# A change to a kernel

A Trainium2 kernel in raw Bass. Each change is traced through the code before it is run; then its result is given, and at the end why.

## The inputs

From the reference program:

~~~python
D_MODEL = 1024
BATCH = 1
SEQ = 256
DEPTH = 2
N_A_LAYERS = DEPTH // 2
N_B_LAYERS = DEPTH - N_A_LAYERS
D_RNN = D_MODEL
LRU_BLOCKS = 4
LRU_BLOCK_W = D_RNN // LRU_BLOCKS
CONV_W = 4
LRU_C = 8.0
N_HEADS = 8
HEAD_DIM = D_MODEL // N_HEADS
ROT_DIM = HEAD_DIM // 4
ROPE_THETA = 500000.0
MOBA_BLOCK = 256
MOBA_TOPK = 3
Q_CHUNK = 64
N_EXPERTS = 64
N_GROUPS = 8
TOPK_GROUPS = 4
TOPK_EXPERTS = 8
D_EXPERT = 256
D_SHARED = 256
ROUTED_SCALE = 2.5
MOE_ROW_BLOCK = 256
PLE_DIM = 256
DN_ALPHA = (2 * DEPTH) ** 0.25
DN_BETA = (8 * DEPTH) ** -0.25
LN_EPS = 1e-5
kernel_name = 'yoco_rglru_moba_moe_deepnorm'
~~~

The reference program's inputs, by name, type and shape:

~~~text
x: float32 [1, 256, 1024]
p: float32 [2, 1, 256, 256]
ln_g: float32 [2, 2, 1024]
ln_b: float32 [2, 2, 1024]
a_w_in: float32 [1, 1024, 2048]
a_b_in: float32 [1, 2048]
a_conv_w: float32 [1, 4, 1024]
a_conv_b: float32 [1, 1024]
a_gate_a_w: float32 [1, 4, 256, 256]
a_gate_a_b: float32 [1, 4, 256]
a_gate_i_w: float32 [1, 4, 256, 256]
a_gate_i_b: float32 [1, 4, 256]
a_lambda: float32 [1, 1024]
a_w_out: float32 [1, 1024, 1024]
kv_ln_g: float32 [1024]
kv_ln_b: float32 [1024]
w_kv: float32 [1024, 2048]
b_w_q: float32 [1, 1024, 1024]
b_w_o: float32 [1, 1024, 1024]
router_w: float32 [2, 1024, 64]
router_b: float32 [2, 64]
exp_w_gate: float32 [2, 64, 1024, 256]
exp_w_up: float32 [2, 64, 1024, 256]
exp_w_down: float32 [2, 64, 256, 1024]
sh_w_gate: float32 [2, 1024, 256]
sh_w_up: float32 [2, 1024, 256]
sh_w_down: float32 [2, 256, 1024]
ple_w: float32 [2, 256, 1024]
ple_gate_w: float32 [2, 1024, 1024]
~~~

## The kernel

This version passes the check below. Parts that the changes do not touch are left out, as marked.

~~~python
from contextlib import ExitStack
import numpy as np
import concourse.bass as bass
from concourse import mybir
F32 = mybir.dt.float32
F32R = mybir.dt.float32r
BF16 = mybir.dt.bfloat16
I32 = mybir.dt.int32
ALU = mybir.AluOpType
ACT = mybir.ActivationFunctionType
AX_X = mybir.AxisListType.X
P = 128
D = 1024
KC = D // P
T = 256
TC = T // P
HALF = 512
NH, DH = 8, 128
# ... lines 19 to 22 left out
DE = 256
# ... lines 24 to 26 left out
LAYERS = 2
ALPHA = float((2 * LAYERS) ** 0.25)
LN_EPS = 1e-5
KV_NORM = 2
# ... lines 31 to 33 left out
NJ = T // CAP
OVER = 32
NCOL = NJ * NE + 1
NOBLK = NJ * NE
# ... lines 38 to 46 left out
IN_GROUP = [g for g in range(GROUPS) for _ in range(SIZES[g])]
# ... lines 48 to 61 left out
def rest_counts():
    counts, table = [0] * 4, {}
    for q in range(0, NE, 2):
        if q >= TAIL or IN_GROUP[q] in HALVED:
# ... lines 66 to 78 stand in the diff
TABLE = 4 + OVER + 8
NITER_MIN = 1
NITER_MAX = 1 + OVER // 4
AWAY = 1000.0
UNIT = 2048
NUNITS = 18
# ... lines 85 to 99 left out
def build(nc, xt_d, x_d, pt_d, cst_d, cstb_d, chan_d, rows_d, tab_d, win_d, gates_d, wout_d, shared_d,
          router_d, experts_d, ple_d, pgate_d, wkv_d, wq_d, wo_d, out_d):
    ctx = ExitStack()
    with ctx:
# ... lines 104 to 108 left out
        z = sb("z", [P, TC, D])
        lnp = sb("lnp", [P, 2, D])
        R = sb("scratch", [P, 3, KC, T])
        z_at, lnp_at, scratch_at = (base + i * TC * D * 4 for i in range(3))
        def split(name, shape, offset):
            return nc.alloc_sbuf_tensor_at(name, shape, F32R, offset=offset)
        x_res = sb("x_res", [P, TC, D])
        R2 = sb("scratch2", [P, R2_SIZE])
        xres_at, scratch2_at = base + 3 * TC * D * 4 + KC * T * 4 * 2, base + 4 * TC * D * 4 + KC * T * 4 * 2
        W = sb("weights", [P, NUNITS, UNIT])
        xT = sb("xT", [P, KC, T])
# ... lines 120 to 126 left out
        mv = sb("mv", [P, TC, 2])
        lnv = sb("lnv", [P, TC, 4])
# ... lines 129 to 137 left out
        flat = R[:, :, :, :].rearrange("p a k t -> p (a k t)")
        at = [0]
# ... lines 140 to 155 left out
        ohT = cut_split("onehot_T", [P, T])
        y_hi = split("y_hi", [P, D], xres_at)
        y_lo = split("y_lo", [P, D], xres_at + D * 4)
        wslot = sb("slot_weight", [P, 1])
        routw = flat[:, 4 * D:5 * D].rearrange("p (k e) -> p k e", k=KC)
        rt = flat[:, 5 * D:6 * D].rearrange("p (a c e) -> p a c e", a=8, c=TC)
        shT = flat[:, 4 * D + 2 * P:4 * D + 2 * P + TC * DE].rearrange("p (f c s) -> p f c s", f=FC, c=TC)
# ... lines 163 to 181 left out
        mwT = flat[:, 4 * D:4 * D + 2 * P]
# ... lines 183 to 185 left out
        oT = xT
        tokm = z
        ropet = R2[:, 12 * P:12 * P + 8 * ROT].rearrange("p (a h d) -> p a h d", a=2, h=4)
        prob = R2[:, 0:6 * P].rearrange("p (b n) -> p b n", b=2)
        prT = z[:, :, :].rearrange("p c n -> p (c n)")[:, 0:4 * 3 * P].rearrange("p (b n) -> p b n", b=4)
# ... lines 191 to 196 stand in the diff
        iota = cst[:, C_IOTA:C_IOTA + CAP]
        small = sem("small_loaded")
        x_in = sem("x_loaded")
# ... lines 200 to 203 left out
        out_s = sem("out_stored")
        names = {}
        def S(name):
            if name not in names:
                names[name] = sem(name)
            return names[name]
        loaded_at, loads_of = {}, [0] * NUNITS
        def planned(name, u):
            loads_of[u] += 16
            loaded_at[name] = (u, loads_of[u])
            return u
        def E(s):
            if s == 5:
                return flat
            u = 15 if s == 6 else 3 * s
            return W[:, u:u + 3, :].rearrange("p a n -> p (a n)")
        loaded_at["win0"] = (0, 0)
# ... lines 221 to 227 left out
        def planned_after(L):
            planned(f"ple_{L}", 3)
            for i in range(4):
                planned(f"pg{i}_{L}", 4 + i)
            planned(f"ln2_{L}", 11)
        def planned_shared(L):
            for i in range(3):
                planned(f"sh{i}_{L}", 3 * SHARED_SLOT + i)
# ... lines 236 to 239 left out
        for name, u in (("wk3", 12), ("wq0", 13), ("wq1", 14), ("wq2", 0), ("wq3", 1), ("wv0", 2), ("wv1", 15), ("wv2", 16),
                        ("wv3", 17)):
# ... lines 242 to 246 left out
        def unit(name):
            return W[:, loaded_at[name][0], :]
        def kmajor(name):
            return unit(name).rearrange("p (k n) -> p k n", k=2)
        def arrived(eng, name):
            u, n = loaded_at[name]
            eng.wait_ge(unit_sem[u], n)
# ... lines 254 to 259 stand in the diff
                sums_at[stage, what] = len(sums_at) + 1
# ... lines 261 to 267 stand in the diff
            return W[:, u, :].rearrange("p (k n) -> p k n", k=4)
        def half(h):
            return slice(h * HALF, h * HALF + HALF)
        def own(c):
            return slice(c * P, c * P + P)
# ... lines 273 to 278 left out
        def _(sp):
            def load(name, src):
                sp.dma_start(unit(name), src).then_inc(unit_sem[loaded_at[name][0]], 16)
            def gate_up(L, p, src):
                sp.dma_start(E(SLOT_OF[p])[:, 0:GU], src[:, 0:GU]).then_inc(S(f"gu{p // 2 % 4}_loaded_{L}"), 16)
            def gate_up_part(L, p, src, part, k0, k1):
                ks = slice(k0 * 2 * DE, k1 * 2 * DE)
                sp.dma_start(E(SLOT_OF[p])[:, ks], src[:, ks]).then_inc(S(f"{GATE_UP[part]}{p // 2 % 4}_loaded_{L}"), 16)
            def down(L, p, src):
                sp.dma_start(E(SLOT_OF[p])[:, GU:EXPERT], src[:, GU:EXPERT]).then_inc(S(f"down{p // 2 % 4}_loaded_{L}"), 16)
# ... lines 289 to 298 left out
            sp.dma_start(xT[:, 4:6, :], xt_d[:, 4:6, :]).then_inc(S("xT2_loaded"), 16)
            first_weights(2)
            for i in range(1, 4):
                load(f"win{i}", win_d[i])
# ... lines 303 to 310 left out
            sp.dma_start(x_res[:, :, :], x_d).then_inc(x_in, 16)
# ... lines 312 to 317 left out
            sp.wait_ge(S("sums"), sums_at["mix0", "t2"])
            sp.wait_ge(S("mix_mm"), 2)
            expert(0, 0)
            def expert_loop(L):
# ... lines 322 to 375 left out
                load(f"ple_{L}", ple_d[L])
                load(f"ln2_{L}", rows_d[(4 * L + 2) * D:(4 * L + 4) * D].rearrange("(a l) -> a l", a=1).broadcast_to([P, 2 * D]))
                for i in range(4):
                    load(f"pg{i}_{L}", pgate_d[L, i])
# ... lines 380 to 382 left out
            for i in range(3):
                load(f"sh{i}_0", shared_d[0, i])
# ... lines 385 to 387 left out
            for i in range(3):
                load(f"wk{i}", wkv_d[0, i])
            last = sp.value_load(tab[0:1, 0, 0, TABLE - 2:TABLE - 1], min_val=NITER_MIN - 1, max_val=NITER_MAX - 1)
            sp.wait_ge(S("down_mm_0"), last * 4 + (2 * GROUPS + 2))
            load("wk3", wkv_d[0, 3])
            load("wq0", wq_d[0])
            load("wq1", wq_d[1])
            load("wq2", wq_d[2])
# ... lines 396 to 405 stand in the diff
            sp.wait_ge(S("x2_out"), TC * 2)
            expert(1, 2)
            sp.wait_ge(S("q_mm"), TC * 2)
            for i in range(3):
                load(f"sh{i}_1", shared_d[1, i])
# ... lines 411 to 413 left out
            sp.wait_ge(S("value_mm"), NH)
            gate_up(1, 4, experts_d[1, 4])
            sp.wait_ge(S("mix_mm"), 2 * MIX)
# ... lines 417 to 428 stand in the diff
            def mm(out, lhsT, rhs, first, last, shared_bank=False):
                return nc.tensor.matmul(out, lhsT, rhs, start=first, stop=last, skip_group_check=shared_bank)
            def bank(b, n=HALF):
                return PS[:, b, 0:n]
            pe.wait_ge(S("pads0"), 1)
            for _ in range(5):
                mm(bank(0, T), z[:, 0, 0:P], z[:, 0, 0:T], True, True)
            for b in range(KC):
                if b == 1:
                    pe.wait_ge(S("win0_2_loaded"), 16)
                elif b and b % 2 == 0:
                    arrived(pe, f"win{b // 2}")
# ... lines 441 to 443 left out
                for k in range(KC):
                    if b == 0 and k % 2 == 0:
                        pe.wait_ge(S(f"xT{k // 2}_loaded"), 16)
                    if b == 0 and k % 4 == 0:
                        pe.wait_ge(S(f"win0_{k // 4}_loaded"), 16)
                    m = mm(bank(4 + b % 4, T), w[:, b % 2, k, :], xT[:, k, :], k == 0, k == KC - 1)
                m.then_inc(S("xb_mm"), 1)
            def gates(b):
                if b == 0:
                    arrived(pe, "gates0")
                    arrived(pe, "gates1")
# ... lines 455 to 458 left out
                for g in range(2):
                    w = unit(f"gates{g}").rearrange("p (n c d) -> p n c d", n=4, c=2)
                    for cc in range(2):
                        m = mm(PS[:, b % 4, g * T:g * T + T], w[:, n, cc, dc * P:dc * P + P],
                               xc[:, 2 * n + cc, :], cc == 0, cc == 1)
                m.then_inc(S("gate_mm"), 1)
            def y_block(b):
                if b % 2 == 0:
                    arrived(pe, f"win{4 + b // 2}")
# ... lines 468 to 472 left out
                for k in range(KC):
                    m = mm(bank(4 + b % 4, T), w[:, b % 2, k, :], xT[:, k, :], k == 0, k == KC - 1)
# ... lines 475 to 480 left out
            def product(L, b, lhs, weight):
                for k in range(4):
                    m = mm(bank(b), lhs[:, k, :], weight[:, k, :], k == 0, k == 3)
                m.then_inc(S("mix_mm"), 1)
            def mix(L):
                A, C, B, E = (mix_bank(L, c, h) for c in range(TC) for h in range(2))
                for i in range(4):
                    arrived(pe, f"{('wout', 'wo')[L]}{i}")
                pe.wait_ge(*(S("hy"), 4) if L == 0 else (S("oT_out"), 2))
                product(L, A, mix_lhs(L, 0, 0), mix_weight(L, 0, 0))
                pe.wait_ge(S("sums"), sums_at[f"mix{L}", "t1"])
                pe.wait_ge(S("sums"), sums_at[f"mix{L}", "s1"])
                product(L, C, SUM[0], weight_sum(L, 0))
# ... lines 494 to 500 stand in the diff
                pe.wait_ge(S("sums"), sums_at[f"mix{L}", "e"])
                for k in range(4):
                    m = mm(bank(C), SUM[3][:, k, :], mix_weight(L, 1, 1)[:, k, :], False, k == 3, True)
                m.then_inc(S("mix_mm"), 1)
                pe.wait_ge(S("sums"), sums_at[f"mix{L}", "t3"])
                product(L, E, SUM[2], mix_weight(L, 0, 1))
            def last_mix(L, i):
                if i == 0:
                    pe.wait_ge(S("sums"), sums_at[f"mix{L}", "t4"])
                for k in range(4):
                    m = mm(bank(6 + i, T), mix_lhs(L, 1, 1)[:, k, :], mix_weight(L, 0, 0)[:, k, i * T:i * T + T],
                           k == 0, k == 3)
                m.then_inc(S(("mix_front", "mix_mm")[i]), 1)
            def turn(src, c, b, done, ready=None, count=0):
                for j in range(2):
                    if ready:
                        pe.wait_ge(S(ready), count + j)
                    for k in range(4):
                        m = nc.tensor.transpose(PS[:, b + j, k * P:k * P + P],
                                                src[:, c, (4 * j + k) * P:(4 * j + k + 1) * P], ident)
                    m.then_inc(S(done), 1)
            def ple(L, c, h):
                for k in range(2):
                    m = mm(bank(4 + 2 * c + h), ptk[:, k, own(c)], kmajor(f"ple_{L}")[:, k, half(h)], k == 0, k == 1)
                return m
            def moe(L):
                def router(c):
                    pe.wait_ge(S("xT_out"), 12 * L + 2 * c + 2)
                    for k in range(KC):
                        m = mm(PS[:, 4 + 2 * c, 0:NE], xT[:, k, own(c)], routw[:, k, L * NE:L * NE + NE], k == 0, k == KC - 1)
                    m.then_inc(S("logit_mm"), 1)
                def residual(c, h):
                    mm(bank(2 * c + h), cst[:, C_AI:C_AI + P], x_res[:, c, half(h)], True, False, True)
# ... lines 534 to 572 left out
                def last_scatter(c, h):
                    mm(bank(2 * c + h), ohT[:, own(c)], y_hi[:, half(h)], False, False, True)
                    mm(bank(2 * c + h), ohT[:, own(c)], y_lo[:, half(h)], False, True, True).then_inc(S(f"summed_{L}"), 1)
# ... lines 576 to 608 left out
                def expert_group(g, it, b, slots, loads, first=False, own_gather=False, next_gather=False,
# ... lines 610 to 683 left out
                    for h in range(2):
                        for f in range(FC):
                            for s, slot in enumerate(slots):
                                r = s * rows
                                m = mm(PS[r:r + rows, 4 + h, :], hT[:, f, r:r + rows],
                                       E(slot)[:, GU + f * D + h * HALF:GU + f * D + h * HALF + HALF],
                                       f == 0, f == FC - 1, True)
                        m.then_inc(S(f"down_mm_{L}"), 1)
                    if first:
# ... lines 693 to 713 left out
                arrived(pe, f"ple_{L}")
                pe.wait_ge(S("ple_in"), 16 * L + 16)
                ple(L, 1, 0)
                pe.wait_ge(S(f"y_out_{L}"), n * 4 + 2 * GROUPS)
# ... lines 718 to 748 stand in the diff
                for k in ks:
                    m = mm(bank(b), lhs[:, k, own(c)], kmajor(f"{name}{k // 2}")[:, k % 2, half(h)], k == 0, k == KC - 1)
                if KC - 1 in ks:
                    m.then_inc(S(done), 1)
            def heads(c, b, count):
                pe.wait_ge(S("rope"), count)
                turn(tokm, c, b, "heads_mm")
            for i in range(4):
                arrived(pe, f"wk{i}")
# ... lines 758 to 764 stand in the diff
            pe.wait_ge(S("xT_out"), 8 + 4)
            pe.wait_ge(S("hT_out"), 2 * KC)
            project(hkT, "wk", 1, 0, 2, "k_mm")
            heads(0, 0, 2)
            project(hkT, "wk", 1, 1, 3, "k_mm")
            for i in range(4):
                arrived(pe, f"wq{i}")
            project(xT, "wq", 0, 0, 4, "q_mm")
            heads(1, 2, 4)
            project(xT, "wq", 0, 1, 5, "q_mm")
            project(xT, "wq", 1, 0, 6, "q_mm")
            heads(0, 4, 6)
            project(xT, "wq", 1, 1, 7, "q_mm")
            def values_in(h, c, ks):
                project(hkT, "wv", c, h, 2 * h + c, "v_mm", ks)
            def head_scores(h):
# ... lines 781 to 783 left out
                mm(PS[:, b, 0:P], qT[:, h, 0:P], kT[:, h, 0:P], True, False, True)
                mm(PS[:, b, 0:P], ident_b, causal_b, False, True, True)
                mm(PS[:, b, P:3 * P], qT[:, h, P:T], kT[:, h, :], True, False, True)
                mm(PS[:, b, 2 * P:3 * P], ident_b, causal_b, False, True, True).then_inc(S("score_mm"), 1)
# ... lines 788 to 795 left out
            def head_values(h):
                b, o = (h // 2) % 2, (h % 2) * T
# ... lines 798 to 847 left out
        def _(act):
            def a(out, in_, f, **kw):
                return nc.scalar.activation(out, in_, f, **kw)
            for j in (0, 1, 3):
                act.dma_start(xT[:, 2 * j:2 * j + 2, :], xt_d[:, 2 * j:2 * j + 2, :]).then_inc(S(f"xT{j}_loaded"), 16)
            act.dma_start(chan[:, :], chan_d).then_inc(S("chan_loaded"), 16)
            def load_norm(n):
                act.dma_start(lnp[:, :, :], rows_d[2 * n * D:2 * (n + 1) * D].rearrange("(a l e) -> a l e", a=1, l=2)
                              .broadcast_to([P, 2, D])).then_inc(S("norm_loaded"), 16)
# ... lines 857 to 867 left out
            act.dma_start(rb[:, :, :], rows_d[8 * D:8 * D + LAYERS * NE].rearrange("(a l e) -> a l e", a=1, l=LAYERS)
                          .broadcast_to([P, LAYERS, NE])).then_inc(small, 16)
# ... lines 870 to 889 left out
            def deviation(q, c):
                act.wait_ge(S("norm_var"), TC * q + c + 1)
                a(lnv[:, c, 0:1], mv[:, c, 1:2], ACT.Sqrt, bias=eps[:, 0:1]).then_inc(S("norm_sd"), 1)
            def copy_xT(n, c, b):
                for j in range(2):
                    act.wait_ge(S("xT_mm"), 4 * n + 2 * c + j + 1)
                    a(xT[:, 4 * j:4 * j + 4, own(c)], PS[:, b + j, :].rearrange("p (k s) -> p k s", k=4), ACT.Copy
                      ).then_inc(S("xT_out"), 1)
            def first_product(L):
                act.wait_ge(S("mix_mm"), MIX * L + 1)
                a(joint, PS[:, mix_bank(L, 0, 0), :], ACT.Copy).then_inc(S("first_out"), 1)
            def moe(L):
                def rounded(c):
# ... lines 903 to 905 left out
                    a(x_hi[:, c, :], x_res[:, c, :], ACT.Copy).then_inc(S("x_hi"), 1)
                def scores(c):
                    act.wait_ge(S("logit_mm"), 2 * L + c + 1)
                    a(score[:, c, :], PS[:, 4 + 2 * c, 0:NE], ACT.Sigmoid).then_inc(S("scored"), 1)
# ... lines 910 to 919 left out
                def gathered(q, bank_no):
                    a(xg[:, 2 * q:2 * q + 2, :].rearrange("p k s -> p (k s)"), PS[:, bank_no, :], ACT.Copy
                      ).then_inc(S(f"gathered_{L}"), 1)
                for q, b in enumerate((6, 5, 7, 4)):
# ... lines 924 to 926 left out
                a(mwT, PS[:, 4, 0:2 * P], ACT.Copy).then_inc(S("rank_t_out"), 1)
                def expert_group(g, it, b, first=False, own_gather=False, next_gather=False):
# ... lines 929 to 933 left out
                    if not first:
# ... lines 935 to 941 left out
                    for h in range(2):
                        act.wait_ge(S(f"down_mm_{L}"), g * 2 + h + 1)
                        a(y_hi[:, half(h)], PS[:, 4 + h, :], ACT.Copy, scale=wslot[:, 0:1]
# ... lines 945 to 948 left out
                        act.wait_ge(S("table"), 1 * L + 1)
                        act.dma_start(ptk[:, :, :], pt_d[:, L]).then_inc(S("ple_in"), 16)
                n = act.value_load(tab[0:1, L, 0, TABLE - 1:TABLE], min_val=NITER_MIN, max_val=NITER_MAX)
# ... lines 952 to 972 stand in the diff
                      scale=chan[:, V_KG + k:V_KG + k + 1], bias=chan[:, V_KB + k:V_KB + k + 1]).then_inc(S("hT_out"), 1)
            def tokens_out(n, mm_done, done, c, h, b):
                act.wait_ge(S(mm_done), n)
                a(tokm[:, c, half(h)], PS[:, b, :], ACT.Copy).then_inc(S(done), 1)
            def heads_out(n, dst, c, b, done):
                act.wait_ge(S("heads_mm"), n)
                a(dst[:, 0:4, own(c)], PS[:, b, :].rearrange("p (k s) -> p k s", k=4), ACT.Copy).then_inc(S(done), 1)
            def values_out(n, h, c):
# ... lines 981 to 989 stand in the diff
            tokens_out(2, "k_mm", "copied", 0, 1, 1)
            tokens_out(3, "k_mm", "copied", 1, 0, 2)
# ... lines 992 to 1009 left out
            def turned(h):
# ... lines 1011 to 1013 left out
                a(prT[:, h % 4, :], PS[:, 6 + h % 2, 0:3 * P], ACT.Copy).then_inc(S("probT_out"), 1)
            def heads_done(j):
                act.wait_ge(S("value_mm"), 2 * j + 2)
                a(oT[:, 2 * j:2 * j + 2, :].rearrange("p k t -> p (k t)"), PS[:, j % 2, :], ACT.Copy
# ... lines 1018 to 1038 left out
            act.dma_start(routw, router_d).then_inc(S("router_loaded"), 16)
            turned(7)
            for j in range(1, 4):
# ... lines 1042 to 1049 stand in the diff
            nc.gpsimd.memset(pads[:, :, 0:3], 0.0).then_inc(S("pads0"), 1)
            nc.gpsimd.memset(eps[:, :], LN_EPS).then_inc(S("pads0"), 1)
            nc.gpsimd.memset(onesr[:, :], 1.0).then_inc(S("pads0"), 1)
# ... lines 1053 to 1056 left out
        def _(dve):
            count = [0]
            def step(ins):
                link(dve, chain, count, ins)
# ... lines 1061 to 1064 left out
            step(v.tensor_scalar(lam[:, 2, :], lam[:, 1, :], 2.0, None, ALU.add))
            step(v.reciprocal(lam[:, 2, :], lam[:, 2, :]))
            step(v.tensor_tensor(lam[:, 2, :], lam[:, 2, :], lam[:, 1, :], ALU.mult))
            step(v.tensor_tensor(lam[:, 3, :], lam[:, 2, :], lam[:, 2, :], ALU.mult))
            step(v.tensor_scalar(lam[:, 4, :], lam[:, 3, :], 1.0 / 17, 1.0 / 15, ALU.mult, ALU.add))
            for m in (13, 11, 9, 7, 5, 3, 1):
                step(v.tensor_tensor(lam[:, 4, :], lam[:, 4, :], lam[:, 3, :], ALU.mult))
                step(v.tensor_scalar(lam[:, 4, :], lam[:, 4, :], 1.0 / m, None, ALU.add))
            step(v.scalar_tensor_tensor(lam[:, 4, :], lam[:, 4, :], 2.0, lam[:, 2, :], ALU.mult, ALU.mult))
            step(v.tensor_scalar(lam[:, 3, :], chan[:, V_LAM:V_LAM + KC], -1.0, 0.0, ALU.mult, ALU.max))
            step(v.tensor_tensor(lam[:, 4, :], lam[:, 4, :], lam[:, 3, :], ALU.add))
            v.tensor_scalar(lam[:, 5, :], lam[:, 4, :], LRU_C / 2, None, ALU.mult).then_inc(S("lam_ready"), 1)
            for b in range(KC):
                dve.wait_ge(S("xb_out"), b + 1)
                x4 = pads[:, b % 4, :]
                step(v.tensor_scalar(xc[:, b, :], x4[:, 0:T], chan[:, V_CW + b:V_CW + b + 1],
                                     chan[:, V_CB + b:V_CB + b + 1], ALU.mult, ALU.add))
                for k in range(1, 4):
                    w = chan[:, V_CW + 8 * k + b:V_CW + 8 * k + b + 1]
                    ins = v.scalar_tensor_tensor(xc[:, b, :], x4[:, k:k + T], w, xc[:, b, :], ALU.mult, ALU.add)
# ... lines 1085 to 1088 left out
            def weight_sums(L):
                b12 = mix_weight(L, 0, 1)
# ... lines 1091 to 1093 left out
                v.tensor_tensor(weight_sum(L, 0), b12, mix_weight(L, 0, 0), ALU.subtract).then_inc(S("sums"), 1)
                for i in range(2, 4):
                    arrived(dve, f"{('wout', 'wo')[L]}{i}")
                dve.wait_ge(S("sums"), sums_at[f"mix{L}", "t1"])
                v.tensor_tensor(weight_sum(L, 1), mix_weight(L, 1, 1), weight_sum(L, 0), ALU.subtract).then_inc(S("sums"), 1)
            def last_weight_sum(L):
                dve.wait_ge(S("mix_mm"), MIX * L + 1)
                dve.wait_ge(S("sums"), sums_at[f"mix{L}", "t2"])
                v.tensor_tensor(mix_weight(L, 0, 0), mix_weight(L, 1, 0), weight_sum(L, 1), ALU.subtract
                                ).then_inc(S("sums"), 1)
# ... lines 1104 to 1128 left out
            def half_stats(c, h, src):
                v.bn_stats(stats[:, c, h, :], src[:, c, half(h)]).then_inc(chain, 1)
                count[0] += 1
            def variance(q, c, n=2):
                dve.wait_ge(chain, count[0])
                v.bn_aggr(mv[:, c, :], stats[:, c, 0:n, :].rearrange("p a b -> p (a b)")).then_inc(S("norm_var"), 1)
                dve.wait_ge(S("norm_var"), TC * q + c + 1)
            def norm(q, c, out, src, z, gains, free=None, n=2):
# ... lines 1137 to 1140 left out
                dve.wait_ge(S("norm_sd"), TC * q + c + 1)
                step(v.reciprocal(lnv[:, c, 1:2], lnv[:, c, 0:1]))
                if free:
                    dve.wait_ge(*free)
                for h in range(2):
                    v.scalar_tensor_tensor(x_res[:, c, half(h)], z[:, c, half(h)], lnv[:, c, 1:2],
                                           gains[:, D + h * HALF:D + h * HALF + HALF], ALU.mult, ALU.add
                                           ).then_inc(S(out), 1)
            def quarter_stats(i, z):
                v.bn_stats(stats[:, 1, i, :], z[:, 1, i * T:i * T + T]).then_inc(chain, 1)
                count[0] += 1
            def added(out, a, b):
                return v.tensor_tensor(out, a, b, ALU.add)
            def scaled(z, c, h, b):
                return v.scalar_tensor_tensor(z[:, c, half(h)], x_res[:, c, half(h)], ALPHA, b, ALU.mult, ALU.add)
            def operand_sums(L):
                a11, a21, a12 = mix_lhs(L, 0, 0), mix_lhs(L, 1, 0), mix_lhs(L, 0, 1)
# ... lines 1158 to 1161 left out
                added(SUM[0], a21, mix_lhs(L, 1, 1)).then_inc(S("sums"), 1)
                dve.wait_ge(S("sums"), sums_at[f"mix{L}", "s1"])
                v.tensor_tensor(SUM[1], SUM[0], a11, ALU.subtract).then_inc(S("sums"), 1)
                dve.wait_ge(S("sums"), sums_at[f"mix{L}", "s2"])
                v.tensor_tensor(SUM[3], a12, SUM[1], ALU.subtract).then_inc(S("sums"), 1)
                v.tensor_tensor(SUM[2], a11, a21, ALU.subtract).then_inc(S("sums"), 1)
                b12 = mix_weight(L, 0, 1)
                v.tensor_tensor(b12, mix_weight(L, 1, 1), b12, ALU.subtract).then_inc(S("sums"), 1)
            def moe(L):
                z_in = (mixed, z)[L]
                A, C, B, E = (PS[:, mix_bank(L, c, h), :] for c in range(TC) for h in range(2))
                operand_sums(L)
                dve.wait_ge(S("mix_mm"), MIX * L + 2)
# ... lines 1175 to 1181 stand in the diff
                dve.wait_ge(S("sums"), sums_at[f"mix{L}", "e"])
                step(added(z_in[:, 1, half(1)], z_in[:, 1, half(1)], joint))
                dve.wait_ge(S("mix_mm"), MIX * L + 4)
                step(scaled(z_in, 0, 0, A))
                half_stats(0, 0, z_in)
                dve.wait_ge(S("mix_mm"), MIX * L + 5)
                step(added(z_in[:, 0, half(1)], z_in[:, 0, half(1)], C))
                half_stats(0, 1, z_in)
# ... lines 1190 to 1193 left out
                step(added(z_in[:, 1, half(1)], z_in[:, 1, half(1)], E))
                step(added(z_in[:, 1, half(0)], z_in[:, 1, half(0)], E))
                quarter_stats(2, z_in)
                quarter_stats(3, z_in)
                for i in range(2):
                    cols = slice(i * T, i * T + T)
                    dve.wait_ge(*((S("mix_front"), L + 1), (S("mix_mm"), MIX * L + MIX))[i])
                    step(added(z_in[:, 1, cols], z_in[:, 1, cols], PS[:, 6 + i, 0:T]))
                    quarter_stats(i, z_in)
                norm(3 * L, 1, "x1_out", z_in[:, 1, :], z_in, gains, n=4)
                def route(c):
                    dve.wait_ge(S("scored"), 2 * L + c + 1)
                    step(v.tensor_tensor(choice[:, c, :], score[:, c, :], rb[:, L, :], ALU.add))
# ... lines 1207 to 1210 left out
                    step(v.tensor_tensor(gs, m8[:, c, :, 0], m8[:, c, :, 1], ALU.add))
# ... lines 1212 to 1248 left out
                v.scalar_tensor_tensor(krow, PS[:, 4, TC * NE:TC * NE + NE], float(NE), cst[:, C_KEY:C_KEY + NE],
                                       ALU.mult, ALU.add).then_inc(S("ranks_read"), 1)
# ... lines 1251 to 1263 left out
                v.tensor_scalar(place, cst[:, C_MAP:C_MAP + 2 * NE], cst[:, C_CM + 2:C_CM + 3], sortv[:, 1:2],
                                ALU.subtract, ALU.is_equal).then_inc(S("placed"), 1)
                def sorted_tables():
# ... lines 1267 to 1272 left out
                    v.tensor_scalar(order[0:1, L, :], PS[0:1, 7, 2 * P + NE:3 * P], 0.0, None, ALU.add).then_inc(S("ordered"), 1)
# ... lines 1274 to 1358 left out
                def column(row, at, top):
                    return dve.value_load(tab[0:1, L, row, bass.ds(at, 1)], min_val=0, max_val=top)
                with dve.Fori(0, n) as i:
                    for b in range(2):
                        def hots():
                            cols = [column(0, i * 4 + (4 + s), NOBLK) for s in range(4)]
                            for s in range(4):
                                for c in range(TC):
                                    ins = v.tensor_scalar(oh[:, c, s * CAP:s * CAP + CAP], iota,
                                                          rankt[:, c, bass.ds(cols[s], 1)], None, ALU.is_equal)
                            return ins
                        def weighted():
                            cols = [column(0, i * 4 + (2 * b + s), NOBLK) for s in range(2)]
                            ps = [column(1, i * 4 + (2 * b + s), NE - 1) for s in range(2)]
                            for s in range(2):
                                for c in range(TC):
                                    ins = v.tensor_scalar(ohw[:, c, s * CAP:s * CAP + CAP], iota,
                                                          rankt[:, c, bass.ds(cols[s], 1)],
                                                          wgtt[:, c, bass.ds(ps[s], 1)], ALU.is_equal, ALU.mult)
                            return ins
# ... lines 1379 to 1390 stand in the diff
                        if (c, h) == (1, 1):
                            continue
                        dve.wait_ge(S(f"summed_{L}"), 2 * h + c + 1)
                        v.bn_stats(stats[:, c, h, :], PS[:, 2 * c + h, :]).then_inc(chain, 1)
                        count[0] += 1
                for c in range(TC):
                    if c:
                        dve.wait_ge(S(f"summed_{L}"), 4)
                        v.bn_stats(stats[:, 1, 1, :], PS[:, 3, :]).then_inc(chain, 1)
                        count[0] += 1
# ... lines 1401 to 1422 stand in the diff
            after(0, n)
            def rope(t, c, h, b):
                src = PS[:, b, :].rearrange("p (h d) -> p h d", d=DH)
                dst = tokm[:, c, half(h)].rearrange("p (h d) -> p h d", d=DH)
# ... lines 1427 to 1433 left out
                v.tensor_tensor(ropet[:, 0], src[:, :, 0:ROT], cc, ALU.mult)
                v.tensor_tensor(ropet[:, 1, :, 0:HR], src[:, :, HR:ROT], s_neg, ALU.mult)
                step(v.tensor_tensor(ropet[:, 1, :, HR:ROT], src[:, :, 0:HR], s_pos, ALU.mult))
                v.tensor_tensor(dst[:, :, 0:ROT], ropet[:, 0], ropet[:, 1], ALU.add).then_inc(S("rope"), 1)
            def heads_out(n, dst, c, b, done):
                dve.wait_ge(S("heads_mm"), n)
                v.tensor_copy(dst[:, 4:8, own(c)], PS[:, b, :].rearrange("p (k s) -> p k s", k=4)).then_inc(S(done), 1)
# ... lines 1441 to 1453 left out
            def probs(h):
                dve.wait_ge(S("exped"), h + 1)
                step(v.reciprocal(mxs[:, h, :, 3], mxs[:, h, :, 2]))
# ... lines 1457 to 1469 left out
def constants():
# ... lines 1471 to 1493 left out
    own = p[:, None] // NE == np.arange(2 * NE)[None, :] // NE
# ... lines 1495 to 1569 left out
~~~

## The check

Each version is built for the chip and then run in the instruction-level simulator with its race detector on. The run must end, and the outputs must be finite and agree with the reference within bounds. A version can fail by a data race, a semaphore race, a deadlock, NaN or inf, wrong values, a read of memory that it has not written, or a refusal by the build. The simulator fills memory that was never written with NaN and refuses most reads of bytes that still belong to an earlier tile.

## Change 1, to the kernel above

~~~diff
--- before.py
+++ after.py
@@ -66,13 +66,13 @@
             counts[q // 2 % 4] += 64 if q == RESIDENT else 32
             table[q // 2] = counts[q // 2 % 4]
     return table
-PIECES = {(L, c, h): [(2 * c + h, 0, HALF)] for L in range(LAYERS) for c in range(TC) for h in range(2)}
-PIECES[1, 1, 1] = [(3, 0, HALF // 2), (0, HALF // 2, HALF // 2)]
 GATE_UP = ("gu", "gu_rest")
 SHARED_SLOT = 4
 SLOT_OF, FREED_BY = ring()
-SEVEN = ("mix0", "mix1")
-SUM_ORDER = {"mix": ("t1", "t2", "s1", "s2", "s4", "s3", "t3", "e", "t4")}
+SEVEN = ("mix0", "pg0", "mix1", "pg1")
+SUM_ORDER = {"mix": ("t1", "t2", "s1", "s2", "s4", "s3", "t3", "e", "t4"),
+             "pg": ("t1", "t2", "s1", "s2", "s4", "s3", "t3", "t4")}
+FIRST_OUT = {"mix0": 1, "pg0": 2, "mix1": 4, "pg1": 5}
 assert FREED_BY[RESIDENT:RESIDENT + 2] == [0, 0]
 REST = rest_counts()
 assert sorted(SLOT_OF[TAIL:TAIL + 2]) == [0, 4] and sorted(SLOT_OF[TAIL + 2:]) == [5, 6]
@@ -191,6 +191,8 @@
         mxs = wgtt[:, 0, :].rearrange("p (h c a) -> p h c a", h=NH, c=TC)
         SUM = [R2[:, i * HALF:i * HALF + HALF].rearrange("p (k s) -> p k s", k=4) for i in range(2)]
         SUM += [flat[:, 5 * D + i * HALF:5 * D + i * HALF + HALF].rearrange("p (k s) -> p k s", k=4) for i in range(2)]
+        GSUM = SUM[:2] + [flat[:, 2 * D + i * HALF:2 * D + i * HALF + HALF].rearrange("p (k s) -> p k s", k=4)
+                          for i in range(2)]
         joint = R2[:, 2 * HALF:3 * HALF]
         PS = ctx.enter_context(nc.psum_tensor("ps", [P, 8, HALF], F32))
         ident = cst[:, C_ID:C_ID + P]
@@ -254,6 +256,8 @@
         def mix_bank(L, c, h):
             return (2 * c + h) ^ (2 * L)
         MIX = 7
+        GATE = 8
+        OUT_PIECES = ((0, 0, HALF), (0, HALF, HALF), (1, HALF, HALF), (1, 0, T), (1, T, T))
         sums_at = {}
         for stage in SEVEN:
             for what in SUM_ORDER[stage[:-1]]:
@@ -261,7 +265,17 @@
         def mix_lhs(L, c, j):
             return (yv, oT)[L][:, 4 * j:4 * j + 4, own(c)]
         def mix_weight(L, j, h):
-            u = loaded_at[("wout0", "wo0")[L]][0] + 2 * j
+            return block_of(("wout0", "wo0")[L], j, h)
+        def gate_weight(L, j, h):
+            return block_of(f"pg0_{L}", j, h)
+        def gate_lhs(c, j):
+            return xT[:, 4 * j:4 * j + 4, own(c)]
+        GATE_BANK = {"A": 0, "B": 2, "C": 1, "D": 3}
+        GATE_LAST = ((2, 3), (2, 0))
+        def gate_sum(i):
+            return W[:, 15 + i, :].rearrange("p (k n) -> p k n", k=4)
+        def block_of(name, j, h):
+            u = loaded_at[name][0] + 2 * j
             return W[:, u:u + 2, :].rearrange("p u (k n) -> p (u k) n", k=2)[:, :, half(h)]
         def weight_sum(L, i):
             u = ((3, 14), (7, 8))[L][i]
@@ -396,10 +410,13 @@
             load("wq3", wq_d[3])
             load("wv0", wkv_d[1, 0])
             sp.wait_ge(S("down_mm_0"), n * 4 + 2 * GROUPS)
-            for i in range(1, 4):
+            load("wv3", wkv_d[1, 3])
+            sp.wait_ge(S("ple_mm"), 1)
+            sp.wait_ge(S("pgate_mm"), 4)
+            sp.wait_ge(S("sums"), sums_at["pg0", "t4"])
+            for i in range(1, 3):
                 load(f"wv{i}", wkv_d[1, i])
-            sp.wait_ge(S("ple_mm"), 1)
-            sp.wait_ge(S("pgate_mm"), TC * 2)
+            sp.wait_ge(S("pgate_mm"), GATE)
             for i in range(4):
                 load(f"wo{i}", wo_d[i])
             sp.wait_ge(S("k_mm"), TC * 2)
@@ -417,12 +434,9 @@
             expert(1, 0)
             expert(1, 1)
             expert_loop(1)
-            for c in range(TC):
-                for h in range(2):
-                    for j, (b, i, w) in enumerate(PIECES[1, c, h]):
-                        sp.wait_ge(S("x_out"), 4 + 2 * c + h + 1 + j)
-                        sp.dma_start(out_d[0, P * c:P * c + P, HALF * h + i:HALF * h + i + w],
-                                     x_res[:, c, HALF * h + i:HALF * h + i + w]).then_inc(out_s, 16)
+            for n, (c, at, w) in enumerate(OUT_PIECES):
+                sp.wait_ge(S("x_out"), len(OUT_PIECES) + n + 1)
+                sp.dma_start(out_d[0, P * c:P * c + P, at:at + w], x_res[:, c, at:at + w]).then_inc(out_s, 16)
             sp.wait_ge(out_s, 16 * (TC * 2 + 1))
         @block.tensor
         def _(pe):
@@ -494,7 +508,7 @@
                 pe.wait_ge(S("sums"), sums_at[f"mix{L}", "t2"])
                 pe.wait_ge(S("sums"), sums_at[f"mix{L}", "s2"])
                 product(L, B, SUM[1], weight_sum(L, 1))
-                pe.wait_ge(S("first_out"), L + 1)
+                pe.wait_ge(S("first_out"), FIRST_OUT[f"mix{L}"])
                 for k in range(4):
                     m = mm(bank(A), mix_lhs(L, 0, 1)[:, k, :], mix_weight(L, 1, 0)[:, k, :], False, k == 3, True)
                 m.then_inc(S("mix_mm"), 1)
@@ -718,31 +732,54 @@
                 for c in range(TC):
                     last_scatter(c, 1)
             def after(L):
-                def pgate(c, h):
-                    for b, i, n in PIECES[L, c, h]:
-                        if b != 2 * c + h:
-                            pe.wait_ge(S("pgate"), 4 * L + b + 1)
-                        for k in range(KC):
-                            if (c, h) == (0, 0) and k % 2 == 0:
-                                arrived(pe, f"pg{k // 2}_{L}")
-                            m = mm(bank(b, n), xT[:, k, own(c)],
-                                   kmajor(f"pg{k // 2}_{L}")[:, k % 2, h * HALF + i:h * HALF + i + n], k == 0, k == KC - 1)
-                        m.then_inc(S("pgate_mm"), 1)
+                stage = f"pg{L}"
+                bank_of = GATE_BANK
+                def product(b, lhs, weight, first=True):
+                    for k in range(4):
+                        m = mm(bank(bank_of[b]), lhs[:, k, :], weight[:, k, :], first and k == 0, k == 3, not first)
+                    m.then_inc(S("pgate_mm"), 1)
+                def last_product(i):
+                    if i == 0:
+                        pe.wait_ge(S("sums"), sums_at[stage, "t4"])
+                        pe.wait_ge(S("gate_sum"), 4 * L + 1)
+                    else:
+                        pe.wait_ge(S("pgate"), 5 * L + 1)
+                        if L == 0:
+                            pe.wait_ge(S("gate_sum"), 4 * L + 2)
+                    for k in range(4):
+                        m = mm(bank(GATE_LAST[L][i], T), gate_lhs(1, 1)[:, k, :], gate_weight(L, 0, 0)[:, k, i * T:i * T + T],
+                               k == 0, k == 3)
+                    m.then_inc(S("pgate_mm"), 1)
                 ple(L, 0, 0)
                 ple(L, 0, 1)
                 turn(x_res, 0, 0, "xT_mm", "x2_out", 4 * L + 1)
                 ple(L, 1, 1).then_inc(S("ple_mm"), 1)
                 pe.wait_ge(S("xT_out"), 12 * L + 4 + 2)
-                pgate(0, 0)
+                arrived(pe, f"pg0_{L}")
+                arrived(pe, f"pg1_{L}")
+                product("A", gate_lhs(0, 0), gate_weight(L, 0, 0))
                 turn(x_res, 1, 2, "xT_mm", "x2_out", 4 * L + 3)
-                pgate(0, 1)
+                arrived(pe, f"pg2_{L}")
+                arrived(pe, f"pg3_{L}")
+                pe.wait_ge(S("first_out"), FIRST_OUT[stage])
+                product("A", gate_lhs(0, 1), gate_weight(L, 1, 0), False)
+                pe.wait_ge(S("sums"), sums_at[stage, "s1"])
+                product("C", GSUM[0], gate_sum(0))
                 pe.wait_ge(S("xT_out"), 12 * L + 4 + 4)
-                pgate(1, 0)
+                pe.wait_ge(S("sums"), sums_at[stage, "s2"])
+                product("B", GSUM[1], gate_sum(1))
+                pe.wait_ge(S("first_out"), FIRST_OUT[stage] + 1)
+                pe.wait_ge(S("sums"), sums_at[stage, "s4"])
+                product("C", GSUM[3], gate_weight(L, 1, 1), False)
+                pe.wait_ge(S("sums"), sums_at[stage, "t3"])
+                product("D", GSUM[2], gate_weight(L, 0, 1))
                 if L == 0:
                     turn(x_res, 0, 0, "xT_mm", "x_out", 1)
+                last_product(0)
+                if L == 0:
                     pe.wait_ge(S("norm_z"), 1)
                     turn(z, 0, 4, "hT_mm")
-                pgate(1, 1)
+                last_product(1)
             moe(0)
             after(0)
             def project(lhs, name, c, h, b, done, ks=range(KC)):
@@ -758,7 +795,8 @@
             pe.wait_ge(S("xT_out"), 8 + 2)
             pe.wait_ge(S("hT_out"), KC)
             project(hkT, "wk", 0, 0, 0, "k_mm")
-            turn(x_res, 1, 2, "xT_mm", "x_out", 3)
+            pe.wait_ge(S("x_out"), len(OUT_PIECES))
+            turn(x_res, 1, 2, "xT_mm")
             pe.wait_ge(S("norm_z"), 2)
             turn(z, 1, 6, "hT_mm")
             project(hkT, "wk", 0, 1, 1, "k_mm")
@@ -952,21 +990,34 @@
                 with act.Fori(0, n) as i:
                     for b in range(2):
                         expert_group(i * 2 + (GROUPS + b), i + ITERS, b, own_gather=b == 0)
-            def gate(L, c, h):
-                for j, (b, i, n) in enumerate(PIECES[L, c, h]):
-                    act.wait_ge(S("pgate_mm"), 4 * L + 2 * c + h + 1 + j)
-                    a(z[:, c, h * HALF + i:h * HALF + i + n], PS[:, b, 0:n], ACT.Sigmoid).then_inc(S("pgate"), 1)
+            def first_gate_product(L):
+                act.wait_ge(S("pgate_mm"), GATE * L + 1)
+                a(joint, PS[:, GATE_BANK["A"], :], ACT.Copy).then_inc(S("first_out"), 1)
+            def fifth_gate_product(L):
+                act.wait_ge(S("pgate_mm"), GATE * L + 3)
+                a(z[:, 1, half(1)], PS[:, GATE_BANK["C"], :], ACT.Copy).then_inc(S("first_out"), 1)
+            def gate(L, n):
+                c, at, w = OUT_PIECES[n]
+                if n == 0:
+                    act.wait_ge(S("pgate_mm"), GATE * L + 2)
+                    src = PS[:, GATE_BANK["A"], :]
+                else:
+                    act.wait_ge(S("gate_sum"), 4 * L + n)
+                    src = z[:, c, at:at + w]
+                a(z[:, c, at:at + w], src, ACT.Sigmoid).then_inc(S("pgate"), 1)
             def after(L):
                 deviation(3 * L + 1, 0)
                 copy_xT(3 * L + 1, 0, 0)
                 deviation(3 * L + 1, 1)
-                gate(L, 0, 0)
+                first_gate_product(L)
                 copy_xT(3 * L + 1, 1, 2)
-                gate(L, 0, 1)
+                gate(L, 0)
+                fifth_gate_product(L)
+                gate(L, 1)
             moe(0)
             after(0)
-            def kv_gain(c, b):
-                for k in range(KC):
+            def kv_gain(c, b, ks=range(KC)):
+                for k in ks:
                     if k % 4 == 0:
                         act.wait_ge(S("hT_mm"), 2 * c + k // 4 + 1)
                     a(hkT[:, k, own(c)], PS[:, b + k // 4, (k % 4) * P:(k % 4 + 1) * P], ACT.Identity,
@@ -981,9 +1032,11 @@
                 act.wait_ge(S("v_mm"), n)
                 a(vt[:, c, half(h)], PS[:, 2 * h + c, :], ACT.Copy).then_inc(S("v_out"), 1)
             deviation(KV_NORM, 0)
-            gate(0, 1, 0)
-            kv_gain(0, 4)
-            gate(0, 1, 1)
+            gate(0, 2)
+            kv_gain(0, 4, range(0, 4))
+            gate(0, 3)
+            gate(0, 4)
+            kv_gain(0, 4, range(4, 8))
             deviation(KV_NORM, 1)
             tokens_out(1, "k_mm", "copied", 0, 0, 0)
             kv_gain(1, 6)
@@ -1042,8 +1095,8 @@
                 heads_done(j)
             moe(1)
             after(1)
-            gate(1, 1, 0)
-            gate(1, 1, 1)
+            for n in range(2, 5):
+                gate(1, n)
         @block.gpsimd
         def _(pool):
             nc.gpsimd.memset(z[:, 0, 0:T], 0.0).then_inc(S("pads0"), 1)
@@ -1175,7 +1228,7 @@
                 scaled(z_in, 1, 1, C).then_inc(S("sums"), 1)
                 last_weight_sum(L)
                 dve.wait_ge(S("mix_mm"), MIX * L + 3)
-                dve.wait_ge(S("first_out"), L + 1)
+                dve.wait_ge(S("first_out"), FIRST_OUT[f"mix{L}"])
                 step(added(joint, joint, B))
                 step(scaled(z_in, 0, 1, joint))
                 step(scaled(z_in, 1, 0, joint))
@@ -1379,12 +1432,73 @@
                         expert_group(i * 2 + (GROUPS + b), i + ITERS, False, hots if b == 0 else None, weighted,
                                      hots_mid=True)
                 return n
-            def gated(L, c, h):
-                for j, (b, i, n) in enumerate(PIECES[L, c, h]):
-                    cols = slice(h * HALF + i, h * HALF + i + n)
-                    dve.wait_ge(S("pgate"), 4 * L + 2 * c + h + 1 + j)
-                    step(v.tensor_tensor(z[:, c, cols], z[:, c, cols], PS[:, 4 + 2 * c + h, i:i + n], ALU.mult))
-                    v.tensor_tensor(x_res[:, c, cols], x_res[:, c, cols], z[:, c, cols], ALU.add).then_inc(S("x_out"), 1)
+            def gated(L, n):
+                c, at, w = OUT_PIECES[n]
+                cols = slice(at, at + w)
+                dve.wait_ge(S("pgate"), 5 * L + n + 1)
+                step(v.tensor_tensor(z[:, c, cols], z[:, c, cols], PS[:, 4 + 2 * c + at // HALF, at % HALF:at % HALF + w], ALU.mult))
+                v.tensor_tensor(x_res[:, c, cols], x_res[:, c, cols], z[:, c, cols], ALU.add).then_inc(S("x_out"), 1)
+            def gate_sums(L):
+                stage = f"pg{L}"
+                a11, a21, a12, a22 = gate_lhs(0, 0), gate_lhs(1, 0), gate_lhs(0, 1), gate_lhs(1, 1)
+                b12 = gate_weight(L, 0, 1)
+                arrived(dve, f"pg0_{L}")
+                arrived(dve, f"pg1_{L}")
+                v.tensor_tensor(gate_sum(0), b12, gate_weight(L, 0, 0), ALU.subtract).then_inc(S("sums"), 1)
+                arrived(dve, f"pg2_{L}")
+                arrived(dve, f"pg3_{L}")
+                dve.wait_ge(S("sums"), sums_at[stage, "t1"])
+                v.tensor_tensor(gate_sum(1), gate_weight(L, 1, 1), gate_sum(0), ALU.subtract).then_inc(S("sums"), 1)
+                dve.wait_ge(S("xT_out"), 12 * L + 4 + 4)
+                added(GSUM[0], a21, a22).then_inc(S("sums"), 1)
+                dve.wait_ge(S("sums"), sums_at[stage, "s1"])
+                v.tensor_tensor(GSUM[1], GSUM[0], a11, ALU.subtract).then_inc(S("sums"), 1)
+                dve.wait_ge(S("sums"), sums_at[stage, "s2"])
+                v.tensor_tensor(GSUM[3], a12, GSUM[1], ALU.subtract).then_inc(S("sums"), 1)
+                v.tensor_tensor(GSUM[2], a11, a21, ALU.subtract).then_inc(S("sums"), 1)
+                v.tensor_tensor(b12, gate_weight(L, 1, 1), b12, ALU.subtract).then_inc(S("sums"), 1)
+            def last_gate_sum(L):
+                dve.wait_ge(S("pgate_mm"), GATE * L + 1)
+                v.tensor_tensor(gate_weight(L, 0, 0), gate_weight(L, 1, 0), gate_sum(1), ALU.subtract).then_inc(S("sums"), 1)
+            def joined(L):
+                dve.wait_ge(S("pgate_mm"), GATE * L + 4)
+                dve.wait_ge(S("first_out"), FIRST_OUT[f"pg{L}"] + 1)
+                step(added(joint, joint, PS[:, GATE_BANK["B"], :]))
+                step(added(z[:, 1, half(1)], z[:, 1, half(1)], joint))
+                dve.wait_ge(S("pgate_mm"), GATE * L + 5)
+                added(z[:, 0, half(1)], joint, PS[:, GATE_BANK["C"], :]).then_inc(S("gate_sum"), 1)
+            def turned_x(c):
+                for j in range(2):
+                    dve.wait_ge(S("xT_mm"), 8 + 2 * c + j + 1)
+                    v.tensor_copy(xT[:, 4 * j:4 * j + 4, own(c)],
+                                  PS[:, 2 * c + j, :].rearrange("p (k s) -> p k s", k=4)).then_inc(S("xT_out"), 1)
+            def joined_last(L):
+                dve.wait_ge(S("pgate_mm"), GATE * L + 6)
+                step(added(z[:, 1, half(0)], joint, PS[:, GATE_BANK["D"], :]))
+                added(z[:, 1, half(1)], z[:, 1, half(1)], PS[:, GATE_BANK["D"], :]).then_inc(S("gate_sum"), 1)
+                if L == 0:
+                    turned_x(0)
+                for i in range(2):
+                    cols = slice(i * T, i * T + T)
+                    dve.wait_ge(S("pgate_mm"), GATE * L + 7 + i)
+                    added(z[:, 1, cols], z[:, 1, cols], PS[:, GATE_LAST[L][i], 0:T]).then_inc(S("gate_sum"), 1)
+                    if i == 0:
+                        gated(L, 2)
+                        if L == 0:
+                            dve.wait_ge(S("x_out"), 3)
+                            quarter_stats(2, x_res)
+                            quarter_stats(3, x_res)
+                for n in (3, 4):
+                    gated(L, n)
+                    if L == 0:
+                        dve.wait_ge(S("x_out"), n + 1)
+                        quarter_stats(n - 3, x_res)
+            def kv_norm(c, n):
+                variance(KV_NORM, c, n)
+                dve.wait_ge(S("norm_sd"), TC * KV_NORM + c + 1)
+                step(v.reciprocal(lnv[:, c, 1:2], lnv[:, c, 0:1]))
+                v.tensor_scalar(z[:, c, :], x_res[:, c, :], mv[:, c, 0:1], lnv[:, c, 1:2], ALU.subtract, ALU.mult
+                                ).then_inc(S("norm_z"), 1)
             def after(L, n):
                 for h in range(2):
                     for c in range(TC):
@@ -1401,22 +1515,22 @@
                     arrived(dve, f"ln2_{L}")
                     norm(3 * L + 1, c, "x2_out", PS[:, 2 * c:2 * c + 2, :].rearrange("p a n -> p (a n)"), z,
                          unit(f"ln2_{L}"), (S(f"summed_{L}"), 4))
-                for c in range(TC):
-                    for h in range(2):
-                        gated(L, c, h)
-                        if L == 0:
-                            dve.wait_ge(S("x_out"), 2 * c + h + 1)
-                            half_stats(c, h, x_res)
-                    if L == 0:
-                        variance(KV_NORM, c)
-                        dve.wait_ge(S("norm_sd"), TC * KV_NORM + c + 1)
-                        step(v.reciprocal(lnv[:, c, 1:2], lnv[:, c, 0:1]))
-                        v.tensor_scalar(z[:, c, :], x_res[:, c, :], mv[:, c, 0:1], lnv[:, c, 1:2], ALU.subtract, ALU.mult
-                                        ).then_inc(S("norm_z"), 1)
-                        for j in range(2):
-                            dve.wait_ge(S("xT_mm"), 8 + 2 * c + j + 1)
-                            v.tensor_copy(xT[:, 4 * j:4 * j + 4, own(c)],
-                                          PS[:, 2 * c + j, :].rearrange("p (k s) -> p k s", k=4)).then_inc(S("xT_out"), 1)
+                gate_sums(L)
+                gated(L, 0)
+                if L == 0:
+                    dve.wait_ge(S("x_out"), 1)
+                    half_stats(0, 0, x_res)
+                last_gate_sum(L)
+                joined(L)
+                gated(L, 1)
+                if L == 0:
+                    dve.wait_ge(S("x_out"), 2)
+                    half_stats(0, 1, x_res)
+                    kv_norm(0, 2)
+                joined_last(L)
+                if L == 0:
+                    kv_norm(1, 4)
+                    turned_x(1)
             dve.wait_ge(small, 16 * 4)
             dve.wait_ge(x_in, 16)
             n = moe(0)
~~~

### Trace

Step 1. Hunks in order.
- Constants: `PIECES` goes; `SEVEN` gains pg0 and pg1, with a pg order of eight sums; `FIRST_OUT` gives counts 1, 2, 4, 5.
- `GSUM`: two operand sums in R2, two in `flat[2D:3D]`.
- Helpers: `GATE = 8`, `OUT_PIECES`, `gate_sum` in units 15 and 16, banks A0, C1, B2, D3, and `GATE_LAST`.
- SP: wv3 stays early; wv1 and wv2 wait for `pgate_mm` 4 and t4; wo waits for 8; five output DMAs.
- PE: `mix` uses `FIRST_OUT`; `after` issues seven products, the last in two halves; a wait on `x_out` 5 is added.
- ACT: two copies on `first_out`, five sigmoids, `kv_gain` split.
- DVE: sums, joins, `gated` by piece, `turned_x`, `kv_norm`.

Step 2. Does the algebra give the product? P1=a11·b11, P2=a12·b21, P5=s1·t1, P6=s2·t2, P3=s4·b22, P7=s3·t3, P4=a22·t4. Here s1=a21+a22, s2=s1-a11, s4=a12-s2, s3=a11-a21, t1=b12-b11, t2=b22-t1, t3=b22-b12 and t4=b21-t2. Bank A ends as P1+P2, the first quarter. `joint`=P1+P6. z[0,h1]=`joint`+P5+P3, which is a11·b12+a12·b22. z[1,h1]=P5+`joint`+P7 is the lower right. z[1,h0]=`joint`+P7+P4 is the lower left, with t4's sign matched by an addition. All four are right.

Step 3. Counts. `pgate_mm` runs P1=1, P2=2, P5=3, P6=4, P3=5, P7=6, halves 7 and 8. ACT asks for 1, 3 and 2; DVE for 1, 4, 5, 6, 7 and 8: each fits. `first_out` becomes 1, then 2 and 3, then 4, then 5 and 6, matching `FIRST_OUT` and its +1. `gate_sum` gives four per layer, and `4 * L + n` for n=1 to 4 names z[0,h1], z[1,h1], z[1,0:T], z[1,T:2T], the pieces of `OUT_PIECES`. The pg sums come out t1, t2, s1, s2, s4, s3, t3, t4, the listed order. `x_out` is five per layer; SP waits 6 to 10, and `out_s` asks for 80, five stores of 16.

Step 4. Is PSUM reused too soon? Banks 0 and 1 hold the transpose of token block 0; PE waits `xT_out` 12L+6 before P1 and before bank 1. Banks 2 and 3 are released at 12L+8 before P6. P2 goes back into bank 0 with start false. Between P1 and P2 only banks 2 and 3 are written, so bank 0's written bits stay set, and `pe.wait_ge(S("first_out"), FIRST_OUT[stage])` keeps ACT's copy apart from PE. The Trainium skill's PSUM page states that two engines on one bank and quadrant collide, and that a matmul without the first flag adds only where the bit is set; both conditions hold. P3 into bank 1 waits `FIRST_OUT[stage] + 1`, after ACT's copy of P5.

Step 5. The last halves. Half 0 takes bank 2 after `gate_sum` 4L+1; DVE's read of B precedes that increment. Half 1 in layer 0 takes bank 3 after `gate_sum` 2, which follows both reads of D. In layer 1 it takes bank 0 after `pgate` 6, the sigmoid that read A. The layer 0 turn into bank 0 waits `x_out` 1 and into bank 1 waits `x_out` 2; each follows the last reader of that bank. `turn(z, 0, 4, "hT_mm")` writes banks 4 and 5 after `norm_z` 1, which follows `gated` pieces 0 and 1. The turn into 2 and 3 waits `x_out` 5, after both halves were read.

Step 6. Does `turned_x(0)` destroy a left operand still wanted? It writes xT columns `own(0)`, read by P1, P2 and the sums; its `xT_mm` 9 comes from PE work after P7. `last_product` reads `gate_lhs(1, 1)`, columns `own(1)`, which `turned_x(1)` overwrites only after `xT_mm` 11, behind both halves in PE order. Nothing is lost.

Step 7. Weights overwritten in place. t3 replaces b12 after t1 read it: s1 and s2 were waited on, and they follow t1 and t2. t4 replaces b11 after `pgate_mm` GATE·L+1, so P1 has finished. t4 reads t2, whose completion is covered by the wait on s2. The vector page warns that one engine's read after its own write needs a wait: s2 on s1, s4 on s2 and t2 on t1 all have one. The joins use `step` before each dependent read; the body of `link` is left out, but printed uses such as `step(scaled(...))` before `half_stats` rely on it the same way.

Step 8. Units 15 and 16 are part of slot 6. DVE writes them after `summed_L` 4 and both norms, behind the last expert matmuls. SP reloads 15 and 16 after P6 (`pgate_mm` 4) and t4, the last reader of unit 16. Unit 17 holds no sum, so early wv3 is safe. wo follows 8, so every pg weight has been read. Later SP loads lie behind that wait as well.

Step 9. `flat[2D:3D]` is inside slot 5, whose reads also end before `summed`. Could `hkT`, whose place is left out, overlap the sums or `joint`? `kv_gain(0, 4, range(0, 4))` follows `gate(0, 2)`, which waits `gate_sum` 2; that follows P7 and the last read of `joint`. Even an overlap would be ordered. Other left-out residents of R2 and flat stay unchecked.

Step 10. Deadlock, layer 0. ACT: deviation, `copy_xT`, deviation, P1 copy, `copy_xT`, gate 0, P5 copy, gate 1, KV deviation, gate 2, four gains, gates 3 and 4, four gains. PE: P1, turn, P2, P5, P6, P3, P7, turn of x_res on `x_out` 1 and 2, half 0, turn of z on `norm_z` 1, half 1. DVE: sums, piece 0, t4, `joined`, piece 1, `kv_norm(0, 2)`, `joined_last`. P5 needs s1, which needs only `xT_out` 8. `kv_norm` needs the fifth `norm_sd`, issued after gate 1. `turned_x(0)` needs the turn, already released by piece 1. Piece 2 needs gate 2 on `gate_sum` 2. Half 1 needs that and `norm_z` 1. Gates 3 and 4 need sums 3 and 4, which need no later ACT work. SP's wait for 8 holds only wo. No cycle appears.

Step 11. z. The P5 copy into z[1,h1] comes after both x2 halves of block 1 were turned, so the norm's reads are over. `kv_norm(0, 2)` rewrites z[0] after pieces 0 and 1 reached `x_out`. Quarter statistics 2 and 3 cover the upper half after `x_out` 3, 0 and 1 after 4 and 5, and `variance` takes four. Operands are SBUF with at most one PSUM input, legal for DVE.

Step 12. Weighing. No fault followed from the printed lines. The riskiest access is P3's accumulation into bank 1 beside ACT's copy of P5, closed by `pe.wait_ge(S("first_out"), FIRST_OUT[stage] + 1)`. The remaining doubt is the left-out layout of R2 and flat, and unprinted waits on `x_out` or `pgate`. A pass is the forecast.

Verdict before the run: it passes the check (chance of passing: 80 in 100).

### Result

The version passed the check. It also gave the right result on a Trainium2 chip.

## Why change 1 passed

A near version failed with a data race:

~~~text
PsumBankConflict: PSUM bank conflict (core 0): Activation READ(ps) and the earlier PE WRITE(ps) both use PSUM bank 2, partitions 0-31, and nothing orders them: the earlier instruction is PE instruction #2128 and engine Activation is only synchronized with PE instructions through #2118.
Prior Instruction I-5772 :  PE Matmult out=[dt.float32@ps_set+1024:[[4096, 128], [1, 512]]] in=[dt.float32@weights_set+11264:[[36864, 128], [1, 512]], dt.float32@xT_set+1280:[[2048, 128], [1, 128]]] start_tensor_calc=False stop_tensor_calc=False tile_size=(128, 128) tile_position=(0, 0) 
[cut]
~~~

From that version to this one:

~~~diff
--- before.py
+++ after.py
@@ -509,5 +509,5 @@
                 pe.wait_ge(S("sums"), sums_at[f"mix{L}", "s2"])
                 product(L, B, SUM[1], weight_sum(L, 1))
-                pe.wait_ge(S("first_out"), L + 1)
+                pe.wait_ge(S("first_out"), FIRST_OUT[f"mix{L}"])
                 for k in range(4):
                     m = mm(bank(A), mix_lhs(L, 0, 1)[:, k, :], mix_weight(L, 1, 0)[:, k, :], False, k == 3, True)
@@ -742,4 +742,5 @@
                     if i == 0:
                         pe.wait_ge(S("sums"), sums_at[stage, "t4"])
+                        pe.wait_ge(S("gate_sum"), 4 * L + 1)
                     else:
                         pe.wait_ge(S("pgate"), 5 * L + 1)
@@ -1228,5 +1229,5 @@
                 last_weight_sum(L)
                 dve.wait_ge(S("mix_mm"), MIX * L + 3)
-                dve.wait_ge(S("first_out"), L + 1)
+                dve.wait_ge(S("first_out"), FIRST_OUT[f"mix{L}"])
                 step(added(joint, joint, B))
                 step(scaled(z_in, 0, 1, joint))
~~~

The easiest place to break was the reuse of `first_out`. Change 1 adds two increments per layer for the gate products, so the counts run 1 in mix0, 2 and 3 in pg0, 4 in mix1, 5 and 6 in pg1. The old wait `L + 1` asks for 2 in layer 1, a value pg0 has already reached, so it holds nothing back.

`pe.wait_ge(S("first_out"), FIRST_OUT[f"mix{L}"])` asks for 4, the increment of `first_product(1)` itself.

The near version kept `L + 1` on PE and on DVE. It also lacked the `gate_sum` wait in `last_product`, which this message does not concern. Its message names a PE write at `ps_set+1024`, bank 2, from `xT_set+1280`, with the start flag false. `mix_bank(1, 0, 0)` is 0 ^ 2 = 2, and 1280 = 5 × 256 is oT's k = 5 in token block 0. That is the second product into bank A in mix1 (the fourth that PE issues there), added while ACT's copy into `joint` reads that bank. The PSUM page says two engines must not touch one bank and quadrant at once. Before the change one increment per layer made `L + 1` exact.

DVE's wait before `added(joint, joint, B)` needed the same 4, or `joint` could be read early; no message shows that pair.

The trace in hindsight. The forecast was right. Step 3 decided it: it counted `first_out` as 1, 2 and 3, 4, 5 and 6 and matched `FIRST_OUT`. It did not say that `L + 1` would already be met in layer 1, nor name bank 2 of mix1; step 12 ranked P3 in bank 1 as riskiest instead.

Step 10 has two false phrases. "needs only `xT_out` 8": s1 also stands behind the four pg arrivals and the wait on t1 in DVE's queue. "SP's wait for 8 holds only wo": everything later on SP's queue waits too, beginning with the `k_mm` wait, as step 8 itself says.

Steps 7 and 9 rested on left-out lines (`link`, the place of `hkT`, R2 and flat); the pass settles those doubts for this check.

To carry over. When a change adds increments to a semaphore that older code waits on by a formula in the layer number, recount every old wait in the second layer and confirm that it names its own increment, above all where it separates two engines on one PSUM bank.
